# A change to a kernel

A Trainium2 kernel in raw Bass. Each change is traced through the code before it is run; then its result is given, and at the end why.

## The inputs

From the reference program:

~~~python
D_MODEL = 2048
BATCH = 1
SEQ = 256
DEPTH = 2
CHUNK = 64
N_EVEN = (DEPTH + 1) // 2
N_ODD = DEPTH // 2
A_HEADS = 8
A_DK = 128
A_DV = 128
A_CONV = 4
B_GROUPS = 8
B_DG = 128
B_BLOCK = 128
A_QK = A_HEADS * A_DK
A_V = A_HEADS * A_DV
B_W = B_GROUPS * B_DG
A_QKV = 2 * A_QK + A_V
IN_COLS = A_QKV + A_V + 2 * A_HEADS + 2 * B_W
MIX_W = A_V + B_W
C_WIDTH = 31
D_FF = 4 * D_MODEL
EPS = 1e-6
kernel_name = "hybrid_deltanet_gmlp_conformer_block"
_drawn_inputs = setup_inputs
def setup_inputs(seed: int = 0) -> dict:
    key = jax.random.key(seed)
    ks = iter(jax.random.split(key, 40))
    def nrm(shape, scale):
        return jax.random.normal(next(ks), shape, jnp.float32) * scale
    def gain(shape):
        return 1.0 + nrm(shape, 0.05)
    dt = jnp.exp(jax.random.uniform(next(ks), (N_EVEN, A_HEADS), jnp.float32,
                                    np.log(1e-3), np.log(1e-1)))
    return {
        "x": nrm((BATCH, SEQ, D_MODEL), 1.0),
        "e_norm": gain((N_EVEN, D_MODEL)),
        "e_w_in": nrm((N_EVEN, D_MODEL, IN_COLS), D_MODEL ** -0.5),
        "e_conv_w": nrm((N_EVEN, A_CONV, A_QKV), A_CONV ** -0.5),
        "e_a_log": jnp.log(jax.random.uniform(next(ks), (N_EVEN, A_HEADS), jnp.float32, 1.0, 16.0)),
        "e_dt_bias": dt + jnp.log(-jnp.expm1(-dt)),
        "e_o_norm": gain((N_EVEN, A_DV)),
        "e_ln_g": gain((N_EVEN, B_W)),
        "e_ln_b": nrm((N_EVEN, B_W), 0.02),
        "e_w_s": nrm((N_EVEN, B_GROUPS, B_BLOCK, B_BLOCK), B_BLOCK ** -0.5),
        "e_b_s": gain((N_EVEN, B_GROUPS, B_BLOCK)),
        "e_w_out": nrm((N_EVEN, MIX_W, D_MODEL), MIX_W ** -0.5),
        "o_norm": gain((N_ODD, D_MODEL)),
        "o_pw1": nrm((N_ODD, D_MODEL, 2 * D_MODEL), D_MODEL ** -0.5),
        "o_pw1_b": nrm((N_ODD, 2 * D_MODEL), 0.02),
        "o_dw": nrm((N_ODD, C_WIDTH, D_MODEL), C_WIDTH ** -0.5),
        "o_dw_b": nrm((N_ODD, D_MODEL), 0.02),
        "o_ln_g": gain((N_ODD, D_MODEL)),
        "o_ln_b": nrm((N_ODD, D_MODEL), 0.02),
        "o_pw2": nrm((N_ODD, D_MODEL, D_MODEL), D_MODEL ** -0.5),
        "o_pw2_b": nrm((N_ODD, D_MODEL), 0.02),
        "f_norm": gain((DEPTH, D_MODEL)),
        "f_w1": nrm((DEPTH, D_MODEL, D_FF), D_MODEL ** -0.5),
        "f_w2": nrm((DEPTH, D_FF, D_MODEL), D_FF ** -0.5),
        "final_norm": gain((D_MODEL,)),
    }
def setup_inputs(seed=0):
    import zlib
    import numpy as np
    out = dict(_drawn_inputs(seed))
    spreads = {}
    factors = {'e_ln_g': 3.197,
     'e_ln_b': 8.0,
     'e_b_s': 2.762,
     'o_norm': 3.056,
     'o_pw1_b': 6.868,
     'o_dw_b': 4.007,
     'o_ln_g': 2.755,
     'o_ln_b': 8.0,
     'o_pw2_b': 5.099,
     'e_o_norm': 4.338}
    for name, (base, spread) in spreads.items():
        noise = np.random.default_rng([zlib.crc32(name.encode()), seed]).standard_normal(out[name].shape)
        drawn = base * np.exp(spread * noise) if base else spread * noise
        out[name] = __import__('jax').numpy.asarray(drawn.astype(out[name].dtype))
    for name, factor in factors.items():
        out[name] = (out[name] * factor).astype(out[name].dtype)
    return out
~~~

## The kernel

This version passes the check below. Parts that the changes do not touch are left out, as marked.

~~~python
from contextlib import ExitStack
import concourse.bass as bass
from concourse import mybir
from concourse.alu_op_type import AluOpType as ALU
F32 = mybir.dt.float32
F32R = mybir.dt.float32r
ACT = mybir.ActivationFunctionType
AX = mybir.AxisListType.X
P = 128
D = 2048
T = 256
KT = D // P
TT = T // P
H = 8
HH = 4
C = 64
NQ = 4
NB = 16
WD = 31
CH_K = 4
CH_N = 512
CH = CH_K * CH_N
RAW = 2
HALF = CH // 2
# ... lines 25 to 32 stand in the diff
WARM = 12
FIRST_WARM = 8
EPS = 1e-6
ACT_TAPS, BLOCK_TAPS, PIVOT_TILE, PIVOT_AT = 24, 8, 8, 5
BLOCKS = ACT_TAPS // BLOCK_TAPS
RING = 4
# ... lines 39 to 44 left out
LEVELS = 6
CONSTS = ["ident", "ones", "upto", "fill", "strict", "lev0t"] + [f"lev{i}" for i in range(1, LEVELS + 1)]
PARAMS, _at = {}, 0
for _n, _w in (("e_norm", KT), ("f_norm0", KT), ("o_norm", KT), ("f_norm1", KT), ("final_norm", KT),
               ("pw1_b", 2 * KT), ("dw_b", KT), ("ln_g", KT), ("ln_b", KT), ("pw2_b", KT),
               ("head_norm", 1), ("a_log", H), ("dt_bias", H), ("eps", 1), ("eps_q", 1)):
    PARAMS[_n] = (_at, _at + _w)
    _at += _w
N_PARAMS = _at
# ... lines 54 to 58 left out
def build(nc, xt, wts, pw1, w_ba, consts, params, conv_w, dw, rows, w_s, pw_hi, pw_lo, out):
    with ExitStack() as ctx:
# ... lines 61 to 88 left out
        pt = sb("pt", [P, N_PARAMS])
# ... lines 90 to 98 left out
        ps = ctx.enter_context(nc.psum_tensor("ps", [P, 8, 512], F32))
# ... lines 100 to 106 left out
        acts = work[:].rearrange("p (n t) -> p n t", t=T)
# ... lines 108 to 110 left out
        def bank(b):
            return ps[:, b, :].rearrange("p (h c) -> p h c", h=HH)
        def per_head(ap):
            return ap.unsqueeze(2).to_broadcast([P, HH, P])
        def all_heads(ap):
            return ap.unsqueeze(1).to_broadcast([P, HH, P])
# ... lines 117 to 119 left out
        const_in, rows_in = sem("const_in"), sem("rows_in")
# ... lines 121 to 135 left out
        x_part = sem("x_part")
        x_new = sem("x_new")
        sq_ready, ssum_part, ssum_ready = sem("sq_ready"), sem("ssum_part"), sem("ssum_ready")
        ms_ready, root_ready, rms_ready = sem("ms_ready"), sem("root_ready"), sem("rms_ready")
        out_raw, out_done = sem("out_raw"), sem("out_done")
        dve_step, act_step = sem("dve_step"), sem("act_step")
# ... lines 142 to 151 stand in the diff
            "glu_scaled", "gate", "z_new", "taps", "prods", "blocks", "fold", "conv", "pivot_sum", "pivot", "pivoted", "ln_sq",
            "sq_used", "ln_sums", "ln_stats",
            "ln_var", "ln_root", "ln_norm", "ln_act", "gained", "last_cross", "last_x", "last_sq")}
# ... lines 155 to 165 stand in the diff
        v_rows, v_sq = (acts[:, 8 + 2 * i:10 + 2 * i, :].rearrange("p g (m c) -> p (g m) c", m=TT) for i in range(2))
        ln_g2, ln_b2, b_s2, w_s2 = (acts[:, 16 + i, :].rearrange("p (g c) -> p g c", g=2) for i in range(4))
        flat_small = small[:].rearrange("p a m h -> p (a m h)")
        def sm(i, n=8):
            return flat_small[:, 16 + 8 * i:16 + 8 * i + n]
        def advance(stream, quarter):
# ... lines 172 to 177 left out
        def tok(m):
            return slice(P * m, P * m + P)
# ... lines 180 to 183 left out
        def in_order(sums):
            return sums.rearrange("p n (i h) -> p n h i", h=TT)
        def halves(ap):
            return ap.rearrange("p n (h i) -> p n h i", h=TT)
        @block.sync
        def _(sp):
            def load_half(chunk, r, h):
# ... lines 191 to 196 stand in the diff
                sp.sem_inc(pre_lo_out[p], 16)
            for j in range(RAW):
                for h in range(j == 0, 2):
                    load_half(j, j, h)
            def split_chunk(i, r, apart=0):
                for h in range(2):
                    sp.wait_ge(lo_ready, 2 * (RAW * i + r) + h - 2 * RAW + 1 - apart)
                    load_half(RAW * i + r, r, h)
            split_chunk(1, 0)
            for dst, src in ((ct[:], consts), (wba_raw[:], w_ba), (cw[:], conv_w)):
                sp.dma_start(dst, src).then_inc(table_in, 16)
            split_chunk(1, 1)
            sp.dma_start(dwt[:], dw).then_inc(dw_in, 16)
            with sp.Fori(2, 2 * G_PW1) as i:
# ... lines 211 to 213 left out
            def pw_load(half, r):
                sp.dma_start(whi[:, r].rearrange("p a b -> p (a b)").bitcast(F32), pw_hi[half]).then_inc(pw_hi_in[r], 16)
                sp.dma_start(wlo[:, r].rearrange("p a b -> p (a b)").bitcast(F32), pw_lo[half]).then_inc(pw_lo_in[r], 16)
            def pw_chunk(g, r):
                sp.wait_ge(pw_used, 3 * g + 3)
                for h in range(2):
                    load_half(4 * G_PW1 + RAW + g, r, h)
            for r in range(SPLIT):
                sp.wait_ge(pre_hi_out[r % 2], 16 * (2 + r // 2))
                sp.wait_ge(pre_lo_out[r % 2], 16 * (2 + r // 2))
                sp.wait_ge(half_free, 8 * G_PW1 + r + 1)
# ... lines 225 to 227 left out
            for p in range(2):
                sp.wait_ge(pre_hi_out[p], 16 * (PRE // 2 + 1))
                sp.wait_ge(pre_lo_out[p], 16 * (PRE // 2 + 1))
            with sp.Fori(0, KT // 2 - 1) as i:
                for g in range(2):
                    for h in range(2):
                        sp.wait_ge(pw_used, 6 * i + 3 * g + h + 1)
# ... lines 235 to 241 left out
            for n, (a, b) in enumerate(OUT_TILES):
                sp.wait_ge(out_raw, n + 1)
                sp.dma_start(out[:, a:b, :], conv[:, a:b, :]).then_inc(out_done, 16)
            sp.wait_ge(out_done, 16 * len(OUT_TILES))
        @block.gpsimd
        def _(pool):
            for i in range(4):
                if i == 0:
                    pool.wait_ge(s["tok"], 2)
# ... lines 251 to 260 left out
            for t in range(PIVOT_TILE):
                pool.wait_ge(s["conv"], t + 1)
                nc.gpsimd.tensor_tensor(conv[:, t, :], conv[:, t, :], pivot, ALU.add).then_inc(s["pivoted"], 1)
            for t in range(POOLED):
# ... lines 265 to 269 left out
                nc.gpsimd.tensor_tensor(ln_sum, ln_sum, conv[:, t, :], ALU.add).then_inc(s["ln_sums"], 1)
# ... lines 271 to 273 left out
                nc.gpsimd.tensor_tensor(ln_sum_sq, ln_sum_sq, ln_squares[:, t % 4, :], ALU.add).then_inc(s["sq_used"], 1)
        @block.scalar
        def _(act):
            side = []
            def copy(dst, src):
                return nc.scalar.activation(dst, src, ACT.Copy)
            def high_part(G, i, skipped=0):
# ... lines 281 to 283 left out
                nc.scalar.activation(whi[:, i % SPLIT].rearrange("p a b -> p (a b)"),
                                     raw[:, r, HALF * (i % 2):HALF * (i % 2) + HALF], ACT.Copy).then_inc(hi_ready, 1)
# ... lines 286 to 295 left out
            def copy_cross(G, par, bias=None, skipped=0):
# ... lines 297 to 301 left out
                if bias is None:
                    copy(cross[:], src).then_inc(cross_ready, 1)
                    return
                for t in range(CH_K):
                    ins = nc.scalar.activation(cross[:, t, :], src[:, t, :], ACT.Identity, bias=bias[:, t:t + 1])
                ins.then_inc(cross_ready, 1)
            def norm_part(e, j, xw, between):
# ... lines 309 to 315 left out
                between()
                if j is not None:
                    act.wait_ge(xg_raw, e + 1)
                    copy(xg[:, 4 * j:4 * j + 4, 0, :], total[:]).then_inc(xg_hi, 1)
            def root(n, at=7):
                act.wait_ge(ms_ready, n + 1)
# ... lines 322 to 328 stand in the diff
                act.dma_start(x[:, a:4 * j + 4, :], xt[:, a:4 * j + 4, :]).then_inc(x_in[j], 16)
            act.wait_ge(const_in, 16)
            copy(flat_small[:, 0:1], eps)
            def first_high(a, b):
                for t in range(a, b):
                    ins = nc.scalar.activation(xg[:, t, 0, :], x[:, t, :], ACT.Copy,
                                               scale=param("e_norm")[:, t:t + 1])
# ... lines 336 to 355 left out
            copy(wba[:, :, 0, :], wba_raw[:]).then_inc(s["wba_hi"], 1)
            split(0, 0)
            root(0)
            def qkvz(G):
# ... lines 360 to 365 left out
                nc.scalar.activation(acts[:, t0:t0 + 4, :], acts[:, t0:t0 + 4, :], ACT.Silu).then_inc(s["qkvz_ready"], 1)
                split(G, 4, 5, 6, 7)
            def gate_steps():
# ... lines 369 to 372 left out
                nc.scalar.activation(flat_small[:, 128:130], ps[:, 6, 128:130], ACT.Sqrt, scale=1.0 / D,
                                     bias=eps).then_inc(s["ba_cross"], 1)
                yield GATES_START + 5
                act.wait_ge(s["ba_sum"], 1)
                nc.scalar.activation(gates[:, 0], gates[:, 5], ACT.Sigmoid).then_inc(s["beta"], 1)
# ... lines 378 to 380 left out
                nc.scalar.activation(flat_small[:, 136:144], param("a_log"), ACT.Exp).then_inc(s["softplus"], 1)
                nc.scalar.activation(gates[:, 2], gates[:, 1], ACT.Exp, scale=-1.0).then_inc(act_step, 1)
                yield GATES_START + 9
                act.wait_ge(act_step, 2)
                nc.scalar.activation(gates[:, 1], gates[:, 2], ACT.Ln, bias=1.0).then_inc(s["softplus"], 1)
                yield GATES_START + 19
                act.wait_ge(s["g"], 2)
                nc.scalar.activation(gates[:, 3], gates[:, 2], ACT.Exp).then_inc(s["gates"], 1)
                nc.scalar.activation(gates[:, 4], gates[:, 4], ACT.Exp).then_inc(s["gates"], 1)
# ... lines 390 to 393 left out
            def mixer_a():
                for b in range(4):
                    hh, m = b // 2, b % 2
                    start = BLOCK_START + BLOCK_TIME * b
                    yield start + AT["tok"]
                    act.wait_ge(s["tok"], b + 1)
                    nc.scalar.activation(buf["sq_k"], bank(4), ACT.Square)
                    nc.scalar.activation(buf["sq_q"], bank(5), ACT.Square).then_inc(s["tok_sq"], 1)
                    yield start + AT["tok"] + 1
                    act.wait_ge(s["ss"], b + 1)
                    nc.scalar.activation(sm(1, 4), sm(0, 4), ACT.Sqrt, bias=eps)
# ... lines 405 to 418 stand in the diff
                    for lev in range(1, LEVELS):
                        yield start + AT["levels"] + 2 * lev - 1
                        act.wait_ge(s["ut_prod"], LEVELS * b + lev)
                        copy(ut, ps[:, 4:6, :]).then_inc(s["t_copy"], 1)
# ... lines 423 to 440 stand in the diff
            def mixer_b():
                for i in range(4):
                    start = 16 * (G_UV + i + 1)
                    yield start + UV_ROWS + 1
                    act.wait_ge(s["gv_center"], i + 1)
                    nc.scalar.activation(v_sq, v_rows, ACT.Square).then_inc(s["gv_sq"], 1)
                    act.wait_ge(s["gv_ss"], i + 1)
                    nc.scalar.activation(sm(6, 4), sm(5, 4), ACT.Sqrt, scale=1.0 / P, bias=eps).then_inc(s["gv_root"], 1)
                    yield start + UV_MIX
                    act.wait_ge(s["gm_out"], i + 1)
                    copy(hid[:, 8 + 2 * i:10 + 2 * i, 0, :], v_act).then_inc(s["gm_hi"], 1)
            side = [stream(mixer_a()), stream(mixer_b())]
            for G in range(3, G_UV):
                qkvz(G)
            for G in range(G_UV, G_WOUT):
                i = G - G_UV
                split(G, 0)
                act.wait_ge(banks_free, G + 3)
# ... lines 459 to 465 stand in the diff
            def x_piece(j):
                act.dma_start(x[:, 4 * j:4 * j + 4, :], xt[:, 4 * j:4 * j + 4, :]).then_inc(x_again[j], 16)
            act.wait_ge(s["mix_a"], 4)
            x_piece(0)
            for j in range(4):
# ... lines 471 to 482 left out
            def pre_high_part(q, j):
# ... lines 484 to 492 left out
                copy(pre_hi[p][:], pre_raw[p][:]).then_inc(pre_high, 1)
            def mlp(base, layer, q, last, last_norm):
                skipped = UNSPLIT * layer
                for j in range(4):
# ... lines 497 to 501 left out
                    copy(hid[:, 4 * j:4 * j + 4, 0, :], padded[:, :, 0:T]).then_inc(hid_hi, 1)
# ... lines 503 to 506 left out
                for j in range(3 if last_norm else 4):
# ... lines 508 to 514 left out
                    if last_norm:
                        for t in range(4 * j, 4 * j + 4):
                            ins = nc.scalar.activation(conv[:, t, :], x[:, t, :], ACT.Copy,
                                                       scale=param("final_norm")[:, t:t + 1])
# ... lines 519 to 539 left out
            def gate(g):
                act.wait_ge(s["glu_scaled"], g + 1)
                w = total[:, 2 * (g % 2) + 1, :]
                nc.scalar.activation(w, w, ACT.Sigmoid, bias=gate_bias[:, g:g + 1]).then_inc(s["gate"], 1)
            def tap_products(g):
                act.wait_ge(s["z_new"], g + 1)
                for b in range(BLOCKS):
# ... lines 547 to 550 left out
                    for i in range(BLOCK_TAPS):
# ... lines 552 to 555 left out
                        else:
                            ins = nc.scalar.activation(dst, window(g, k), ACT.Identity, scale=w,
                                                       bias=param("dw_b")[:, g:g + 1])
# ... lines 559 to 567 left out
            for g in range(KT):
                gate(g)
                tap_products(g)
                if g == PIVOT_AT:
                    act.wait_ge(s["pivot_sum"], 1)
                    nc.scalar.activation(pivot, ps[:, 7, 0:T], ACT.Copy, scale=-1.0 / (2 * P)).then_inc(s["pivot"], 1)
# ... lines 574 to 587 left out
            nc.scalar.activation(sq_part[:], sq_part[:], ACT.Sqrt, bias=eps).then_inc(s["ln_root"], 1)
            for j in range(4):
                act.wait_ge(s["ln_norm"], j + 1)
                for t in range(4 * j, 4 * j + 4):
                    ins = nc.scalar.activation(conv[:, t, :], conv[:, t, :], ACT.Silu, scale=param("ln_g")[:, t:t + 1],
                                               bias=param("ln_b")[:, t:t + 1])
                ins.then_inc(s["ln_act"], 1)
                act.wait_ge(s["ln_act"], j + 1)
                copy(hid[:, 4 * j:4 * j + 4, 0, :], conv[:, 4 * j:4 * j + 4, :]).then_inc(hid_hi, 1)
# ... lines 597 to 614 left out
            for n in range(4):
                if n < 3:
                    act.wait_ge(half_free, SPLIT + 8 * (G_END - 1 - UNSPLIT) + 2 * n + 2)
                    copy(cross[:, n, :], ps[:, 4 + n, T:2 * T]).then_inc(s["last_cross"], 1)
# ... lines 619 to 624 left out
        def _(dve):
            tt = nc.vector.tensor_tensor
            stt = nc.vector.scalar_tensor_tensor
            chain = [0]
            side = []
            def link(ins):
                chain[0] += 1
                ins.then_inc(dve_step, 1)
                dve.wait_ge(dve_step, chain[0])
            def low_part(G, i, skipped=0):
                dve.wait_ge(hi_ready, 8 * (G - skipped) + i + 1)
                tt(wlo[:, i % SPLIT].rearrange("p a b -> p (a b)"),
                   raw[:, i // 2 % RAW, HALF * (i % 2):HALF * (i % 2) + HALF],
                   whi[:, i % SPLIT].rearrange("p a b -> p (a b)").bitcast(F32), ALU.subtract).then_inc(lo_ready, 1)
# ... lines 639 to 648 left out
            def leave_psum(G, par, skipped=0):
                dve.wait_ge(cross_ready, G - G_MLP0 - skipped + 1)
                tt(halves(total[:]), in_order(ps[:, 4 * par:4 * par + 4, 0:T]), in_order(cross[:]),
                   ALU.add).then_inc(banks_free, 1)
                dve.wait_ge(banks_free, G + 3)
            def products(G):
                dve.wait_ge(half_free, SPLIT + 8 * G + 8)
                return in_order(ps[:, NARROW_BANK[G]:NARROW_BANK[G] + 2, :].rearrange("p b (n t) -> p (b n) t", t=T))
            def by_token(ap, n):
                return ap.unsqueeze(1).to_broadcast([P, n, T])
            def norm_part(e, j, gain, first, G=None, unsplit=False, skipped=0, pre=None):
# ... lines 660 to 671 left out
                nc.vector.tensor_reduce(ssum[:] if first else sq_part[:], squares, AX, ALU.add).then_inc(ssum_part, 1)
                dve.wait_ge(ssum_part, e + 1)
                if j == 3:
                    tt(ssum[:], ssum[:], sq_part[:], ALU.add).then_inc(ssum_ready, 1)
# ... lines 676 to 680 left out
                if gain is not None and not unsplit:
                    hi_parts = e + 1 - (2 if e >= 12 else 0)
                    dve.wait_ge(xg_hi, hi_parts)
                    tt(xg[:, 4 * j:4 * j + 4, 1, :], total[:], xg[:, 4 * j:4 * j + 4, 0, :].bitcast(F32),
                       ALU.subtract).then_inc(xg_ready, 1)
# ... lines 686 to 691 left out
            def pre_low_part(q, j):
# ... lines 693 to 695 left out
                tt(pre_lo[p][:], pre_raw[p][:], pre_hi[p][:].bitcast(F32), ALU.subtract).then_inc(pre_low, 1)
            def rms_of(n):
                dve.wait_ge(root_ready, n + 1)
                nc.vector.reciprocal(rms[:], sq_part[:]).then_inc(rms_ready, 1)
                dve.wait_ge(rms_ready, n + 1)
            dve.wait_ge(const_in, 16)
# ... lines 702 to 723 left out
            tt(wba[:, :, 1, :], wba_raw[:], wba[:, :, 0, :].bitcast(F32), ALU.subtract).then_inc(s["wba_ready"], 1)
# ... lines 725 to 727 left out
            def qkvz(G):
# ... lines 729 to 737 left out
                tt(halves(padded[:, :, 3:3 + T]), products(G), halves(by_token(rms[:], 4)), ALU.mult).then_inc(banks_free, 1)
# ... lines 739 to 753 left out
            def gate_steps():
# ... lines 755 to 766 left out
                yield GATES_START + 11
                dve.wait_ge(s["softplus"], 2)
                link(stt(gates[:, 1], gates[:, 6], 0.0, gates[:, 1], ALU.max, ALU.add))
                stt(gates[:, 1], gates[:, 1], -1.0, flat_small[:, 136:144].unsqueeze(1).to_broadcast([P, TT, H]),
                    ALU.mult, ALU.mult).then_inc(s["g"], 1)
                yield GATES_START + 17
                dve.wait_ge(s["gc_prod"], 1)
                link(nc.vector.tensor_copy(gates[:, 2], ps[:, 6, 0:16].rearrange("p (m h) -> p m h", m=TT)))
                tt(gates[:, 4], ps[:, 6, 16:32].rearrange("p (m h) -> p m h", m=TT), gates[:, 2],
                   ALU.subtract).then_inc(s["g"], 1)
# ... lines 777 to 780 left out
            def mixer_a():
                for b in range(4):
                    hh, m = b // 2, b % 2
                    start = BLOCK_START + BLOCK_TIME * b
                    heads = slice(HH * hh, HH * hh + HH)
                    beta, g, gc, eg, et = (gates[:, i, m, heads] for i in range(5))
                    yield start - 1
                    if b == 0:
                        dve.wait_ge(s["gates"], 2)
                    tt(buf["lg"], all_heads(const("upto")), per_head(g), ALU.mult).then_inc(s["lg"], 1)
                    yield start + AT["tok"]
# ... lines 792 to 837 stand in the diff
                    yield start + AT["o"]
                    dve.wait_ge(s["o_prod"], b + 1)
                    z0 = 24 + HH * hh
                    dve.wait_ge(s["qkvz_ready"], 4 * hh + 4)
                    stt(buf["gate_out"], bank(6), param("head_norm"), acts[:, z0:z0 + HH, tok(m)], ALU.mult,
                        ALU.mult).then_inc(s["gated"], 1)
                    dve.wait_ge(s["mix_hi"], b + 1)
                    dst = hid[:, HH * hh:HH * hh + HH, :, tok(m)]
                    tt(dst[:, :, 1, :], buf["gate_out"], dst[:, :, 0, :].bitcast(F32), ALU.subtract).then_inc(s["mix_a"], 1)
                    dve.wait_ge(s["mix_a"], b + 1)
            def mixer_b():
                by_row = lambda ap: ap.unsqueeze(2).to_broadcast([P, 2 * TT, P])
                four = lambda ap: ap.rearrange("p (g m) c -> p g m c", m=TT)
                for i in range(4):
# ... lines 852 to 854 left out
                    link(nc.vector.tensor_reduce(sm(8, 4), bank(7), AX, ALU.add))
                    link(nc.vector.tensor_scalar(sm(8, 4), sm(8, 4), 1.0 / P, None, ALU.mult))
                    tt(v_rows, bank(7), by_row(sm(8, 4)), ALU.subtract).then_inc(s["gv_center"], 1)
                    yield start + UV_ROWS + 1
                    dve.wait_ge(rows_in, 64 * (i + 1))
                    link(nc.vector.memset(w_s2[C:P, :, 0:C], 0.0))
                    dve.wait_ge(s["gv_sq"], i + 1)
                    nc.vector.tensor_reduce(sm(5, 4), v_sq, AX, ALU.add).then_inc(s["gv_ss"], 1)
# ... lines 863 to 867 left out
                    tt(four(v_rows), four(v_rows), twice(ln_b2), ALU.add).then_inc(s["gv_norm"], 1)
# ... lines 869 to 875 left out
                    tt(dst[:, :, 1, :], v_act, dst[:, :, 0, :].bitcast(F32), ALU.subtract).then_inc(s["mix_b"], 1)
# ... lines 877 to 879 left out
            for G in range(G_UV, G_WOUT):
                if G > G_UV:
                    dve.wait_ge(s["uv_ready"], G - G_UV)
                tt(halves(total[:]), products(G), halves(by_token(rms[:], 4)), ALU.mult).then_inc(banks_free, 1)
# ... lines 884 to 886 left out
            for j in range(4):
# ... lines 888 to 890 left out
                tt(halves(w), halves(w), products(G), ALU.add).then_inc(banks_free, 1)
# ... lines 892 to 911 left out
            def mlp(base, layer, q, last, gain):
                skipped = UNSPLIT * layer
                for j in range(4):
# ... lines 915 to 921 left out
                    stt(padded[:, :, 0:T], total[:], 0.0, total[:], ALU.max, ALU.mult).then_inc(hid_raw, 1)
                    split(G, 2, skipped=skipped)
                    dve.wait_ge(hid_hi, n + 4 * layer + 1)
                    tt(hid[:, 4 * j:4 * j + 4, 1, :], padded[:, :, 0:T], hid[:, 4 * j:4 * j + 4, 0, :].bitcast(F32),
                       ALU.subtract).then_inc(hid_ready, 1)
# ... lines 927 to 944 left out
            def add_blocks(g, b):
# ... lines 946 to 948 left out
                tt(folds, block_of(g, 0) if b == 1 else folds, block_of(g, b), ALU.add).then_inc(s["blocks"], 1)
# ... lines 950 to 956 left out
            def add_folds(g):
                dve.wait_ge(s["fold"], 3 * g + 3)
                dve.wait_ge(s["taps"], DVE_TAPS * (g + 1))
                tt(conv[:, g, :], conv[:, g, :], folds[:, 0, :], ALU.add).then_inc(s["conv"], 1)
# ... lines 961 to 972 left out
            def gated(g):
                dve.wait_ge(s["gate"], g + 1)
                par = 2 * (g % 2)
                stt(zwin[:, g % 4, 32:32 + T], total[:, par, :], param("pw1_b")[:, g:g + 1], total[:, par + 1, :],
                    ALU.add, ALU.mult).then_inc(s["z_new"], 1)
# ... lines 978 to 1023 left out
            def low_half(j):
                dve.wait_ge(hid_hi, 17 + j)
                tt(hid[:, 4 * j:4 * j + 4, 1, :], conv[:, 4 * j:4 * j + 4, :], hid[:, 4 * j:4 * j + 4, 0, :].bitcast(F32),
                   ALU.subtract).then_inc(hid_ready, 1)
# ... lines 1028 to 1052 left out
            for n in range(4):
                w = x[:, 12 + n:13 + n, :]
                sums = in_order(ps[:, 4 + n:5 + n, 0:T])
                if n < 3:
                    dve.wait_ge(s["last_cross"], n + 1)
                    link(tt(halves(total[:, n:n + 1, :]), sums, in_order(cross[:, n:n + 1, :]), ALU.add))
                    tt(w, w, total[:, n:n + 1, :], ALU.add).then_inc(s["last_x"], 1)
# ... lines 1060 to 1065 left out
                else:
                    dve.wait_ge(half_free, SPLIT + 8 * (G_END - UNSPLIT))
                    tt(halves(w), halves(w), sums, ALU.add).then_inc(s["last_x"], 1)
# ... lines 1069 to 1074 left out
        def _(pe):
            mm = nc.tensor.matmul
            def narrow_group(G, operand, ready, order=range(KT)):
                pe.wait_ge(banks_free, G + 1)
                for i in range(8):
# ... lines 1080 to 1082 left out
                    for k in range(CH_K // 2):
                        kt = CH_K // 2 * i + k
# ... lines 1085 to 1098 left out
            def group(G, par, operand, ready, counts, skipped=0, norm=None):
                pe.wait_ge(banks_free, G + 1)
                for i in range(8):
# ... lines 1102 to 1107 left out
                    for k in range(CH_K // 2):
                        kt = CH_K // 2 * i + k
# ... lines 1110 to 1116 left out
            def last_group(G):
                pe.wait_ge(banks_free, G + 1)
                for i in range(8):
# ... lines 1120 to 1122 left out
                    for k in range(8):
                        kt = 8 * (i % 2) + k
                        first, last = kt == 0, kt == KT - 1
# ... lines 1126 to 1138 left out
            def pw1_group(g):
# ... lines 1140 to 1144 left out
                for i in range(2):
# ... lines 1146 to 1151 left out
                    for k in range(4):
                        kt = 4 * i + k
# ... lines 1154 to 1162 left out
                for k in range(8):
                    kt = 8 + k
                    if g == 0 and k % 4 == 0:
                        pe.wait_ge(xg_raw, 9 + kt // 4)
# ... lines 1167 to 1204 left out
            pe.wait_ge(const_in, 16)
# ... lines 1206 to 1222 left out
            def transposes(b, src):
                for h in range(HH):
                    ins = nc.tensor.transpose(bank(b)[:, h, :], src(h), const("ident"))
                return ins
            def products(b, left, right):
                for h in range(HH):
                    ins = mm(bank(b)[:, h, :], left[:, h, :], right[:, h, :], start=True, stop=True)
                return ins
            def sums(b, left, right, step):
                for h in range(HH):
                    ins = mm(bank(b)[:, h, :], left[:, h, :], right[:, h, :], start=(step == 0 and h == 0),
                             stop=(step == 1), skip_group_check=True)
                return ins
            def mixer_a():
                for b in range(4):
                    hh, m = b // 2, b % 2
                    start = BLOCK_START + BLOCK_TIME * b
                    yield start + AT["tok"]
                    pe.wait_ge(s["qkvz_ready"], 4 * hh + 3)
                    if b:
                        pe.wait_ge(s["gated"], b)
                        pe.wait_ge(s["state"], (b + 1) // 2)
                    else:
                        pe.wait_ge(s["g"], 2)
                    transposes(4, lambda h: acts[:, 8 + HH * hh + h, tok(m)])
                    transposes(5, lambda h: acts[:, HH * hh + h, tok(m)])
                    transposes(6, lambda h: acts[:, 16 + HH * hh + h, tok(m)]).then_inc(s["tok"], 1)
# ... lines 1250 to 1278 stand in the diff
                        ins.then_inc(s["ut_prod"], 1)
# ... lines 1280 to 1294 stand in the diff
                        ins = sums(4, buf["attnT"], buf["v_new"], 1)
                    else:
                        products(4, buf["attnT"], buf["v_new"])
                        ins = products(5, buf["kt"], buf["v_new"])
                    ins.then_inc(s["s_prod"], 1)
                    yield start + AT["o"]
                    pe.wait_ge(s["o_norm"], b + 1)
                    transposes(6, lambda h: buf["o_n"][:, h, :]).then_inc(s["o_prod"], 1)
            def mixer_b():
                for i in range(4):
# ... lines 1305 to 1311 left out
                    for g in range(2):
                        for m in range(TT):
                            ins = nc.tensor.transpose(bank(7)[:, TT * g + m, :], v_act[:, g, tok(m)], const("ident"))
# ... lines 1315 to 1395 left out
    for lev in range(LEVELS + 1):
# ... lines 1397 to 1401 left out
def kernel(**inputs):
# ... lines 1403 to 1434 left out
    params = {"e_norm": tiles(a["e_norm"][0]), "f_norm0": tiles(a["f_norm"][0]), "o_norm": tiles(a["o_norm"][0]),
# ... lines 1436 to 1460 left out
~~~

## The check

Each version is built for the chip and then run in the instruction-level simulator with its race detector on. The run must end, and the outputs must be finite and agree with the reference within bounds. A version can fail by a data race, a semaphore race, a deadlock, NaN or inf, wrong values, a read of memory that it has not written, or a refusal by the build. The simulator fills memory that was never written with NaN and refuses most reads of bytes that still belong to an earlier tile.

## Change 1, to the kernel above

~~~diff
--- before.py
+++ after.py
@@ -25,8 +25,8 @@
 SPLIT = 4
 G_QKVZ, G_UV, G_WOUT, G_MLP0, G_PW1, G_PW2, G_MLP1, G_END = 0, 8, 12, 16, 48, 56, 60, 92
 NEVER = 1 << 30
-GATES_START, BLOCK_START, BLOCK_TIME = 32, 59, 33
-AT = {"tok": 0, "gb": 8, "feat": 10, "attn": 12, "t_prod": 14, "levels": 15, "w": 27, "v": 28, "s": 29, "o": 31}
+GATES_START, BLOCK_START, BLOCK_TIME = 32, 59, 35
+AT = {"tok": 0, "gb": 8, "feat": 10, "t_prod": 15, "levels": 16, "w": 28, "s": 30, "o": 32}
 UV_ROWS, UV_MIX = 6, 12
 NARROW_BANK = [0, 2] * 6 + [0, 4, 6, 4]
 UNSPLIT = G_PW2 - G_PW1
@@ -142,10 +142,9 @@
         s = {n: sem(n) for n in (
             "wba_hi", "wba_ready", "ba_prod", "ba_cross", "ba_sum", "beta", "softplus", "g", "gc_prod", "gates",
             "qkvz_raw", "qkvz_ready", "uv_ready",
-            "tok", "tok_sq", "ss", "root", "normed", "q_decayed", "lg", "gb", "kb_copy", "decay_in", "decay",
-            "feat_dve", "feat", "feat_act", "attn", "attn_copy", "inv0", "t_prod",
+            "tok", "tok_sq", "ss", "root", "normed", "q_decayed", "lg", "gb", "eg_row", "decay_in", "decay",
+            "attn_copy", "inv0", "t_prod", "ks_prod", "rhs",
             "t_copy", "y_prod", "z", "ut_prod", "u_copy",
-            "w_prod", "w_copy",
             "v_prod", "v_copy", "s_prod", "state",
             "o_sq", "o_ss", "o_root", "o_norm", "o_prod", "gated", "mix_hi", "mix_a",
             "gv_prod", "gv_center", "gv_sq", "gv_ss", "gv_root", "gv_norm", "mixed", "gm_out", "gm_hi", "mix_b",
@@ -155,11 +154,9 @@
         block = ctx.enter_context(nc.Block())
         slots = [x_space[:, i, :] for i in range(8)] + [work[:, 8192 + 512 * i:8192 + 512 * i + 512] for i in range(8)]
         buf = {n: slots[i].rearrange("p (h c) -> p h c", h=HH) for i, n in enumerate(
-            ["lg", "kn", "qn", "kb", "vb", "kd", "kt", "qd", "knT", "kbT", "qnT", "qdT", "decay", "attnT", "state",
+            ["lg", "C", "U", "T", "vb", "o_n", "kt", "eg_row", "Z", "ks", "v_new", "qdT", "decay", "attnT", "state",
              "decay_s"])}
-        for later, first in (("sq_k", "knT"), ("sq_q", "kbT"), ("C", "kn"), ("U", "qn"), ("T", "kb"), ("Z", "knT"),
-                             ("wT", "kbT"), ("v_new", "qnT"), ("o_sq", "decay"), ("o_n", "kd"),
-                             ("gate_out", "kt")):
+        for later, first in (("sq_k", "Z"), ("sq_q", "ks"), ("o_sq", "decay"), ("gate_out", "kt")):
             buf[later] = buf[first]
         ut = x_space[:, 2:4, :]
         u_act, v_act = (acts[:, 2 * i:2 * i + 2, :] for i in range(2))
@@ -191,6 +188,7 @@
                 part = slice(HALF * h, HALF * h + HALF)
                 sp.dma_start(raw[:, r, part], wts[chunk][:, part]).then_inc(raw_in[2 * r + h], 16)
             load_half(0, 0, 0)
+            sp.dma_start(pt[:], params).then_inc(const_in, 16)
             sp.sem_inc(pre_low, 1)
             for p in range(2):
                 sp.sem_inc(pre_hi_out[p], 16)
@@ -322,7 +320,6 @@
                 nc.scalar.activation(sq_part[:], ps[:, at, 0:T], ACT.Sqrt, scale=1.0 / D, bias=eps).then_inc(root_ready, 1)
             eps, eps_q = param("eps"), param("eps_q")
             gate_bias = param("pw1_b")[:, KT:2 * KT]
-            act.dma_start(pt[:], params).then_inc(const_in, 16)
             act.dma_start(x[:, 0:2, :], xt[:, 0:2, :]).then_inc(x_first, 16)
             for j in range(4):
                 a = 4 * j if j else 2
@@ -405,14 +402,10 @@
                     nc.scalar.activation(sm(1, 8)[:, 4:8], sm(0, 8)[:, 4:8], ACT.Sqrt, scale=float(P), bias=eps_q).then_inc(s["root"], 1)
                     yield start + AT["gb"]
                     act.wait_ge(s["gb"], b + 1)
-                    copy(buf["kbT"], bank(6)).then_inc(s["kb_copy"], 1)
+                    if m:
+                        nc.scalar.activation(buf["eg_row"], bank(4), ACT.Exp).then_inc(s["eg_row"], 1)
                     act.wait_ge(s["decay_in"], b + 1)
                     nc.scalar.activation(buf["decay"], buf["lg"], ACT.Exp).then_inc(s["decay"], 1)
-                    yield start + AT["feat"]
-                    act.wait_ge(s["feat"], b + 1)
-                    copy(buf["qnT"], bank(4)).then_inc(s["feat_act"], 1)
-                    if m:
-                        copy(buf["qdT"], bank(5)).then_inc(s["feat_act"], 1)
                     yield start + AT["t_prod"]
                     act.wait_ge(s["t_prod"], b + 1)
                     copy(buf["T"], bank(5)).then_inc(s["t_copy"], 1)
@@ -423,18 +416,14 @@
                     yield start + AT["levels"] + 2 * LEVELS - 1
                     act.wait_ge(s["ut_prod"], LEVELS * b + LEVELS)
                     copy(buf["U"], bank(4)).then_inc(s["u_copy"], 1)
-                    if m:
-                        yield start + AT["w"]
-                        act.wait_ge(s["w_prod"], hh + 1)
-                        nc.scalar.activation(buf["wT"], bank(5), ACT.Copy, scale=-1.0).then_inc(s["w_copy"], 1)
-                    yield start + AT["v"]
+                    yield start + AT["w"]
                     act.wait_ge(s["v_prod"], b + 1)
                     copy(buf["v_new"], bank(6)).then_inc(s["v_copy"], 1)
                     yield start + AT["s"]
                     act.wait_ge(s["s_prod"], b + 1)
                     nc.scalar.activation(buf["o_sq"], bank(4), ACT.Square).then_inc(s["o_sq"], 1)
                     act.wait_ge(s["o_ss"], b + 1)
-                    nc.scalar.activation(sm(3, 4), sm(2, 4), ACT.Sqrt, scale=1.0 / P, bias=eps).then_inc(s["o_root"], 1)
+                    nc.scalar.activation(sm(3, 4), sm(2, 4), ACT.Sqrt).then_inc(s["o_root"], 1)
                     yield start + AT["o"]
                     act.wait_ge(s["gated"], b + 1)
                     copy(hid[:, 4 * hh:4 * hh + 4, 0, tok(m)], buf["gate_out"]).then_inc(s["mix_hi"], 1)
@@ -459,7 +448,7 @@
                 if i:
                     act.wait_ge(s["mix_b"], i)
                 else:
-                    act.wait_ge(s["tok"], 2)
+                    act.wait_ge(s["v_prod"], 2)
                 nc.scalar.activation(u_act, total[:, 0:2, :], ACT.Gelu)
                 nc.scalar.activation(v_act, total[:, 2:4, :], ACT.Gelu).then_inc(s["uv_ready"], 1)
                 split(G, 1, 2, 3, 4, 5, 6, 7)
@@ -792,46 +781,52 @@
                     dve.wait_ge(s["tok_sq"], b + 1)
                     nc.vector.tensor_reduce(sm(0, 4), buf["sq_k"], AX, ALU.add)
                     nc.vector.tensor_reduce(sm(0, 8)[:, 4:8], buf["sq_q"], AX, ALU.add).then_inc(s["ss"], 1)
-                    tt(buf["vb"], bank(6), per_head(beta), ALU.mult)
                     yield start + AT["tok"] + 2
                     dve.wait_ge(s["root"], b + 1)
-                    link(nc.vector.reciprocal(sm(4), sm(1)))
-                    tt(buf["kn"], bank(4), per_head(sm(4, 4)), ALU.mult)
-                    link(tt(buf["qn"], bank(5), per_head(sm(4, 8)[:, 4:8]), ALU.mult))
-                    tt(buf["kb"], buf["kn"], per_head(beta), ALU.mult).then_inc(s["normed"], 1)
-                    yield start + AT["tok"] + 3
-                    if m:
-                        tt(buf["qd"], buf["qn"], per_head(eg), ALU.mult).then_inc(s["q_decayed"], 1)
-                    else:
-                        tt(buf["kt"], buf["kn"], per_head(et), ALU.mult)
+                    k_root, q_root = sm(1, 4), sm(1, 8)[:, 4:8]
+                    factor, tail, q_eps = sm(10, 4), sm(10, 8)[:, 4:8], sm(11, 4)
+                    link(nc.vector.reciprocal(sm(4, 4), k_root))
+                    tt(buf["vb"], bank(6), per_head(k_root), ALU.mult)
+                    stt(q_eps, q_root, EPS, q_root, ALU.mult, ALU.mult)
+                    link(tt(factor, sm(4, 4), sm(4, 4), ALU.mult))
+                    ins = tt(factor, factor, beta, ALU.mult)
+                    if m == 0:
+                        link(ins)
+                        link(tt(tail, factor, et, ALU.mult))
+                        ins = tt(buf["kt"], bank(4), per_head(tail), ALU.mult)
+                    ins.then_inc(s["normed"], 1)
                     yield start + AT["gb"]
                     dve.wait_ge(s["gb"], b + 1)
                     link(tt(buf["lg"], bank(4), per_head(gc), ALU.subtract))
                     tt(buf["lg"], buf["lg"], all_heads(const("fill")), ALU.min).then_inc(s["decay_in"], 1)
-                    nc.vector.tensor_copy(buf["knT"], bank(5)).then_inc(s["feat_dve"], 1)
-                    if m:
-                        dve.wait_ge(s["normed"], b + 1)
-                        tt(buf["kd"], buf["kb"], per_head(eg), ALU.mult)
                     yield start + AT["feat"]
+                    dve.wait_ge(s["normed"], b + 1)
                     dve.wait_ge(s["decay"], b + 1)
+                    link(tt(buf["decay"], buf["decay"], per_head(factor), ALU.mult))
                     link(tt(buf["decay_s"], buf["decay"], all_heads(const("strict")), ALU.mult))
-                    dve.wait_ge(s["feat"], b + 1)
-                    link(tt(buf["C"], bank(6), buf["decay_s"], ALU.mult))
+                    link(tt(buf["C"], bank(5), buf["decay_s"], ALU.mult))
                     link(tt(buf["C"], buf["C"], all_heads(const("ident")), ALU.add))
                     tt(buf["U"], buf["C"], all_heads(const("lev0t")), ALU.mult).then_inc(s["inv0"], 1)
-                    yield start + AT["attn"]
-                    dve.wait_ge(s["attn"], b + 1)
-                    tt(buf["attnT"], bank(4), buf["decay"], ALU.mult).then_inc(s["attn_copy"], 1)
+                    tt(buf["attnT"], bank(6), buf["decay"], ALU.mult).then_inc(s["attn_copy"], 1)
+                    if m:
+                        dve.wait_ge(s["eg_row"], hh + 1)
+                        tt(buf["qdT"], acts[:, HH * hh:HH * hh + HH, tok(m)], buf["eg_row"],
+                           ALU.mult).then_inc(s["q_decayed"], 1)
                     for lev in range(1, LEVELS + 1):
                         yield start + AT["levels"] + 2 * lev - 2
                         dve.wait_ge(s["y_prod"], LEVELS * b + lev)
                         tt(buf["Z"], bank(6), all_heads(const(f"lev{lev}")), ALU.mult).then_inc(s["z"], 1)
+                    if m:
+                        dve.wait_ge(s["ks_prod"], hh + 1)
+                        link(tt(buf["ks"], bank(5), per_head(eg), ALU.mult))
+                        tt(buf["vb"], buf["vb"], buf["ks"], ALU.subtract).then_inc(s["rhs"], 1)
                     yield start + AT["s"]
                     if m == 0:
                         dve.wait_ge(s["s_prod"], b + 1)
                         nc.vector.tensor_copy(buf["state"], bank(5)).then_inc(s["state"], 1)
                     dve.wait_ge(s["o_sq"], b + 1)
-                    nc.vector.tensor_reduce(sm(2, 4), buf["o_sq"], AX, ALU.add).then_inc(s["o_ss"], 1)
+                    link(nc.vector.tensor_reduce(sm(2, 4), buf["o_sq"], AX, ALU.add))
+                    stt(sm(2, 4), sm(2, 4), 1.0 / P, q_eps, ALU.mult, ALU.add).then_inc(s["o_ss"], 1)
                     dve.wait_ge(s["o_root"], b + 1)
                     link(nc.vector.reciprocal(sm(7, 4), sm(3, 4)))
                     tt(buf["o_n"], bank(4), per_head(sm(7, 4)), ALU.mult).then_inc(s["o_norm"], 1)
@@ -1250,29 +1245,24 @@
                     yield start + AT["gb"]
                     pe.wait_ge(s["normed"], b + 1)
                     mm(ps[:, 4, :], const("ones"), buf["lg"].rearrange("p h c -> p (h c)"), start=True, stop=True)
-                    transposes(5, lambda h: buf["kn"][:, h, :])
-                    transposes(6, lambda h: buf["kb"][:, h, :]).then_inc(s["gb"], 1)
-                    yield start + AT["feat"]
-                    pe.wait_ge(s["feat_dve"], b + 1)
-                    pe.wait_ge(s["kb_copy"], b + 1)
-                    transposes(4, lambda h: buf["qn"][:, h, :])
-                    if m:
-                        transposes(5, lambda h: buf["qd"][:, h, :])
-                    products(6, buf["knT"], buf["kbT"]).then_inc(s["feat"], 1)
-                    yield start + AT["attn"]
-                    pe.wait_ge(s["feat_act"], 3 * hh + 2 * m + 1)
-                    products(4, buf["knT"], buf["qnT"]).then_inc(s["attn"], 1)
+                    keys, queries = (acts[:, n + HH * hh:n + HH * hh + HH, tok(m)] for n in (8, 0))
+                    products(5, keys, keys)
+                    products(6, keys, queries).then_inc(s["gb"], 1)
                     yield start + AT["t_prod"]
                     pe.wait_ge(s["inv0"], b + 1)
                     transposes(5, lambda h: buf["U"][:, h, :]).then_inc(s["t_prod"], 1)
                     for lev in range(1, LEVELS + 1):
                         yield start + AT["levels"] + 2 * lev - 2
                         pe.wait_ge(s["t_copy"], LEVELS * b + lev)
+                        if lev == 1:
+                            pe.wait_ge(s["attn_copy"], b + 1)
                         products(6, buf["C"], buf["T"]).then_inc(s["y_prod"], 1)
+                        if m and lev == LEVELS:
+                            products(5, keys, buf["state"]).then_inc(s["ks_prod"], 1)
                         yield start + AT["levels"] + 2 * lev - 1
                         pe.wait_ge(s["z"], LEVELS * b + lev)
-                        if lev == 1:
-                            pe.wait_ge(s["attn_copy"], b + 1)
+                        if m and lev == 1:
+                            pe.wait_ge(s["eg_row"], hh + 1)
                         ins = products(4, buf["Z"], buf["U"])
                         if lev < LEVELS:
                             ins = products(5, buf["U"], buf["Z"])
@@ -1280,15 +1270,11 @@
                     yield start + AT["w"]
                     pe.wait_ge(s["u_copy"], b + 1)
                     if m:
-                        products(5, buf["kd"], buf["U"]).then_inc(s["w_prod"], 1)
-                        pe.wait_ge(s["state"], hh + 1)
-                        sums(6, buf["U"], buf["vb"], 0)
+                        pe.wait_ge(s["rhs"], hh + 1)
+                    products(6, buf["U"], buf["vb"]).then_inc(s["v_prod"], 1)
+                    if m:
+                        pe.wait_ge(s["q_decayed"], hh + 1)
                         sums(4, buf["qdT"], buf["state"], 0)
-                        yield start + AT["v"]
-                        pe.wait_ge(s["w_copy"], hh + 1)
-                        sums(6, buf["wT"], buf["state"], 1).then_inc(s["v_prod"], 1)
-                    else:
-                        products(6, buf["U"], buf["vb"]).then_inc(s["v_prod"], 1)
                     yield start + AT["s"]
                     pe.wait_ge(s["v_copy"], b + 1)
                     if m:
~~~

### Trace

1. Hunks in order.
- Constants: `BLOCK_TIME` 33 to 35; `AT` loses attn and v, last entry o = 32.
- Semaphores: `eg_row`, `ks_prod`, `rhs` added; kb_copy, feat*, attn, w_* removed.
- Slots renamed: C, U, T, o_n, eg_row, Z, ks, v_new get slots 1, 2, 3, 5, 7, 8, 9, 10; `sq_k`=Z, `sq_q`=ks, `o_sq`=decay, `gate_out`=kt.
- The `pt` load moves from the ACT queue to SP.
- ACT: `eg_row` exp from bank 4; feature copies and the wT copy go; o_root loses scale and bias.
- ACT UV: wait `tok` 2 becomes `v_prod` 2.
- DVE: scaling moves into `factor`, `tail`, `q_eps` (sm 10, 11), decay, vb and ks.
- PE: keys and queries come straight from `acts`; ks product in bank 5; one v product in bank 6.

2. Algebra. Let r = k_root and w = u·r/beta. The old recurrence u_j = beta_j(v_j − Σ kn_j·kn_i d u_i) becomes w_j = r_j v_j − Σ k_j·k_i (beta_i/r_i²) d w_i. `factor` = beta/r² multiplies decay per partition. Row i is the source, since lg holds gc_j − gc_i. `kt` = k·factor·et gives the same state, and attnT with factor gives o·q_root. The mean square then needs EPS·q_root², which is `q_eps`, so the bare Sqrt agrees. For m=1, `ks` = (k·state)·eg is subtracted from vb. Values match.

3. Is `pt` still loaded once before its readers? `sp.dma_start(pt[:], params).then_inc(const_in, 16)` replaces the ACT issue; ACT, DVE and PE wait `const_in` 16. That closes it.

4. Buffer reuse. Z as sq_k: ACT writes it for block b after `ut_prod` 6(b−1)+6, when PE has finished with Z. ks as sq_q: its last reader feeds `rhs`, then `v_prod`, which ACT waited on. decay as o_sq: ACT rewrites decay after `o_ss`. kt at b=2: DVE has passed `mix_hi` 2, so gate_out is read. vb: PE's v product precedes the `s_prod`, `o_sq` chain that DVE waited on. `ut = x_space[:, 2:4, :]` still matches U and T in slots 2 and 3. No stale slot.

5. Do mixer_b's `acts` writes reach keys or queries still in use? Block 1 reads acts 0..3 and 8..11. u_act and v_act are acts 0..3, v_rows and v_sq 8..11. ACT now waits `v_prod` 2. PE issues that after `rhs` 1, so ks and qdT are finished, qdT preceding rhs on DVE. Blocks 2 and 3 use 4..7 and 12..15, outside those. The pool still waits `tok` 2, but ln_g2 to w_s2 are acts 16..19, read only by the tok transposes. Safe.

6. DVE small vectors. `link` closes the reciprocal and the first factor product. For m=0 both factor and tail are linked before use; for m=1 factor carries `normed`, and feat waits `normed` b+1. q_eps is followed by a linked instruction. `link` on the o_sq reduction precedes the stt. Whether sm(10) and sm(11), columns 96 to 107, have another owner lies in left-out lines.

7. Semaphore counts. eg_row, ks_prod, rhs and q_decayed rise once per odd block, to 1 at b=1 and 2 at b=3, and are waited at hh+1. t_copy rises six times a block (T plus levels 1 to 5), so at lev 6 PE's wait 6b+6 means ACT has left bank 5 before ks is written there. state 1 is already waited at tok for b=1, state 2 at b=3.

8. Could the longer schedule deadlock? b=3 starts at 59+105 = 164 and its o point is 196, past 16·12 = 192; the old one was 189. ACT waits `mix_a` 4 right after the G=11 loop. At i=1 the passing loop waits `mix_b` 1 after split(9,0), and that needs the gm_hi copy at 144+12 = 156. So split(9,0) must already advance beyond 156, about one group ahead; split(11,7) then passes 196. PE's W_out tile order is left out and cannot be judged.

9. PSUM at gb for PE. `normed` follows DVE's reads of bank 6 (vb) and, for m=0, bank 4 (kt). ACT's squares of banks 4 and 5 precede it through tok_sq. Bank 6 holds k·q until attnT is read, and PE waits `attn_copy` before lev 1 writes it. Bank 5 holds k·k until C is read, then `inv0`. Bank 4 is rewritten at lev 1 after `inv0` and, for m=1, `eg_row`. Every PE overwrite is ordered.

10. PSUM at gb between the readers, first for m=0, b=0: ACT reads no PSUM there; DVE reads bank 4 for lg. Clean. For m=1, b=1: ACT runs `act.wait_ge(s["gb"], b + 1)` then `activation(buf["eg_row"], bank(4), ACT.Exp)`. DVE runs `dve.wait_ge(s["gb"], b + 1)` then `link(tt(buf["lg"], bank(4), per_head(gc), ALU.subtract))`. Both are released by gb = 2 and both read all 128 partitions of bank 4.

11. Is one placed before the other? ACT waits `decay_in` only after issuing the exp; DVE waits `eg_row` only later, before qdT. PE's `eg_row` wait protects only the later bank write. So nothing orders the two reads. By the Trainium skill's PSUM page, ScalarE and VectorE on one bank and quadrant collide even read against read, returning wrong data with an error. Before the change ACT took bank 6 here while DVE took 4 and 5. b=3 repeats the pattern.

12. Remaining pairs. At s, ACT reads bank 4 and DVE copies bank 5; DVE's own bank 4 read follows `o_sq`. At level 6, ACT reads bank 4 and DVE banks 6 and 5. While ACT copies v_new from bank 6, PE writes bank 4. No second conflict.

13. Weighing. Values, counts and slot reuse hold. The one open place is bank 4 at gb in odd blocks, two engines with no order, first met at b=1. It depends on the check counting read against read as a bank conflict; if it does not, the version should pass. The forecast leans to a PSUM bank conflict.

Verdict before the run: it fails with a data race (chance of passing: 47 in 100).

### Result

The version failed with a data race.

~~~text
PsumBankConflict: PSUM bank conflict (core 0): DVE READ(ps) and the earlier Activation READ(ps) both use PSUM bank 4, partitions 0-31, and nothing orders them: the earlier instruction is Activation instruction #118 and engine DVE is only synchronized with Activation instructions through #117.
Prior Instruction I-714 : ACT Activation wait:S[gb]>=2 out=[dt.float32@x_space_51_set+3584:[[4096, 128], [1, 512]]] in=[dt.float32@ps_set+2048:[[4096, 128], [1, 512]], 0, 1, 0] func=ActivationFunctionType.Exp  update:S[eg_row]++1
Current Instruction I-4203 : DVE TensorTensor wait:S[gb]>=2 out=[dt.float32@x_space_51_set:[[4096, 128], [1, 512]]] in=[dt.float32@ps_set+2048:[[4096, 128], [1, 512]], dt.float32@gates_set+40:[[128, 128], [1, 4], [0, 128]]] op=AluOpType.subtract  update:S[dve_step]++1
~~~

## Trying a fix

Steps 10 and 11 found it: Activation #118 (I-714, the `eg_row` exp) and DVE's I-4203 (subtract into `lg`) both read bank 4 after `gb` >= 2. A repair can order them; taking ACT's existing `decay_in` wait before the exp adds no new wait.

~~~diff
--- before.py
+++ after.py
@@ -403,7 +403,7 @@
                     yield start + AT["gb"]
                     act.wait_ge(s["gb"], b + 1)
+                    act.wait_ge(s["decay_in"], b + 1)
                     if m:
                         nc.scalar.activation(buf["eg_row"], bank(4), ACT.Exp).then_inc(s["eg_row"], 1)
-                    act.wait_ge(s["decay_in"], b + 1)
                     nc.scalar.activation(buf["decay"], buf["lg"], ACT.Exp).then_inc(s["decay"], 1)
                     yield start + AT["t_prod"]
~~~

`decay_in` rises after the linked subtract, so DVE has left bank 4 before ACT reads it, in both odd blocks. DVE needs nothing from `eg_row` before raising `decay_in`, so no cycle forms, and all counts stay. PE still waits `eg_row` before rewriting bank 4. What remains is a fault that this one hid, in the W_out schedule or in left-out owners of the `sm(10)` and `sm(11)` columns; that risk is moderate. Chance of passing: 83 in 100.

The patched version passed the check.

The run bears out the bank 4 fault and shows no second one; the patched version was not run on a chip. The patch cures the fault: all three instructions remain, and ACT's read now follows DVE's subtract and min. It gives up only the overlap of the `eg_row` exp with those two, of which the subtract could not share bank 4 anyway. In change 1 without this patch, a wait by DVE in odd blocks for `eg_row` ahead of its subtract would also order the reads; together with the patch it would deadlock, since ACT's exp then waits for `decay_in`.

## Why change 1 failed

The deciding rule comes from the message and from the Trainium skill's PSUM page: ScalarE and VectorE may not be on one bank and quadrant at once, read against read included. By that page, overlapping reads on a chip raise an error and mostly return wrong data. Before the change, separate banks protected these lines: ACT copied bank 6 while DVE read banks 4 and 5.

The trace in hindsight. The forecast was right. Steps 10 and 11 decided it: they name the two instructions, the bank and the missing order.

Step 13's doubt, whether two reads count as a conflict, is settled: they do. The patched version keeps the rest of the change, so step 8's deadlock question and step 6's doubt about the owners of `sm(10)` and `sm(11)` did not become failures there. Step 8 rested partly on left-out lines: how `split` moves the streams and PE's W_out order. Step 12 named no second conflict, and none was reported for the patched version.

To carry over. When a change adds or moves a ScalarE or VectorE access to a PSUM bank, look for accesses by the other engine to the same bank and quadrant, and require that the waits, directly or through a chain, order the two even if neither writes. Two accesses released by the same semaphore value, as here, have no order from that wait.
